# A change to a kernel

A Trainium2 kernel in Tile for eight cores. Each change is traced through the code before it is run; then its result is given, and at the end why.

## The inputs

From the reference program:

~~~python
D_MODEL = 1024
BATCH = 1
SEQ = 512
DEPTH = 1
DEC_BATCH = 1
DEC_SEQ = 1024
PAST_LEN = 128
D_MIX = D_MODEL
D_HYENA = D_MIX // 2
D_RET = D_MIX - D_HYENA
HYENA_ORDER = 2
N_RET_HEADS = 4
RET_HEAD_DIM = D_RET // N_RET_HEADS
RET_CHUNK = 128
D_FF = 2816
FILT_EMB = 33
FILT_BANDS = (FILT_EMB - 1) // 2
FILT_HIDDEN = 64
ROPE_BASE = 10000.0
NORM_EPS = 1e-6
HYENA_TARGET = 1e-2
FAST_DECAY_PCT = 0.3
SLOW_DECAY_PCT = 1.5
D_IN = (HYENA_ORDER + 1) * D_HYENA + 4 * D_RET
kernel_name = 'hybrid_hyena_retention_encoder'
~~~

The reference program's inputs, by name, type and shape, before any split over the cores:

~~~text
x_prompt: bfloat16 [1, 512, 1024]
x_sample: bfloat16 [1, 1024, 1024]
ffn1_pre_g: bfloat16 [1, 1024]
ffn1_w1: bfloat16 [1, 1024, 2816]
ffn1_w3: bfloat16 [1, 1024, 2816]
ffn1_w2: bfloat16 [1, 2816, 1024]
ffn1_post_g: bfloat16 [1, 1024]
mix_pre_g: bfloat16 [1, 1024]
w_in: bfloat16 [1, 1024, 3584]
short_w: bfloat16 [1, 3, 1536]
short_b: bfloat16 [1, 1536]
filt_w1: bfloat16 [1, 33, 64]
filt_b1: bfloat16 [1, 64]
filt_w2: bfloat16 [1, 64, 64]
filt_b2: bfloat16 [1, 64]
filt_w3: bfloat16 [1, 64, 64]
filt_b3: bfloat16 [1, 64]
filt_w4: bfloat16 [1, 64, 2048]
filt_freq: bfloat16 [1, 64]
hyena_bias: bfloat16 [1, 2, 512]
ret_log_decay_f: bfloat16 [1, 4]
ret_log_decay_b: bfloat16 [1, 4]
w_out: bfloat16 [1, 1024, 1024]
mix_post_g: bfloat16 [1, 1024]
ffn2_pre_g: bfloat16 [1, 1024]
ffn2_w1: bfloat16 [1, 1024, 2816]
ffn2_w3: bfloat16 [1, 1024, 2816]
ffn2_w2: bfloat16 [1, 2816, 1024]
ffn2_post_g: bfloat16 [1, 1024]
~~~

## The kernel

This version passes the check below. Parts that the changes do not touch are left out, as marked.

~~~python
import math
from contextlib import ExitStack
import ml_dtypes
import numpy as np
import concourse.bass as bass
import concourse.tile as tile
from concourse import mybir
from concourse.libnrt import ArmIdentity
from concourse.kernels.custom_comms.operand import get_peer_info
from concourse.kernels.custom_comms.mesh import (
    tile_mesh_allgather_device,
    tile_mesh_alltoall_device,
)
BF = mybir.dt.bfloat16
I32 = mybir.dt.int32
F32 = mybir.dt.float32
AF = mybir.ActivationFunctionType
OP = mybir.AluOpType
GROUPS = [list(range(8))]
EPS = 1e-6
D = 1024
FF = 2816
NFT = FF // 128
NT = 192
ALL8 = ("core_a", "core_b", "hbm")
MAGIC = 12582912.0
LNEXP = "natural_log_exp_and_others"
ACT = mybir.EngineType.Activation
def input_shard_spec():
    return {
        "x_prompt": (None, ALL8, None),
        "x_sample": (None, ALL8, None),
        "hyena_bias": (None, None, ALL8),
        "ret_log_decay_f": (None, ("core_a", "core_b")),
        "ret_log_decay_b": (None, ("core_a", "core_b")),
    }
def _bf(a):
    return np.ascontiguousarray(np.asarray(a, dtype=np.float32).astype(ml_dtypes.bfloat16))
def _f32(a):
    return np.ascontiguousarray(np.asarray(a, dtype=np.float32))
def _dft(L):
    H = L // 2
# ... lines 43 to 50 left out
    T = H // 128
    def pack(ms):
        a = np.stack(ms)
        return a.reshape(4, T, 128, H).transpose(2, 0, 1, 3).reshape(128, 4 * T * H)
    return pack([m[o] for o in order]), pack([m[o].T for o in order])
def _tables():
# ... lines 57 to 71 left out
        be = (np.cos(phi) - np.sin(phi)).reshape(-1, 128)
# ... lines 73 to 78 left out
    for j in range(6):
        L = 1024 if j < 4 else 512
# ... lines 81 to 113 left out
def kernel(tc, ins, outs):
    nc = tc.nc
    pid = nc.partition_id()
    PE, V, S, G, SP = nc.tensor, nc.vector, nc.scalar, nc.gpsimd, nc.sync
# ... lines 118 to 120 left out
    with order, stack, nc.allow_non_contiguous_dma(reason="small vectors"):
        P = stack.enter_context(tc.sbuf_pool(name="persist", bufs=1))
        W = stack.enter_context(tc.sbuf_pool(name="wts", bufs=8))
        N = stack.enter_context(tc.sbuf_pool(name="norm", bufs=2))
        psA = stack.enter_context(tc.psum_pool(name="psA", bufs=4))
        psM = stack.enter_context(tc.psum_pool(name="psM", bufs=3))
        psS = stack.enter_context(tc.psum_pool(name="psS", bufs=1))
        def mmt(shape, dt=F32):
            return psM.tile(shape, dt, name="mm", tag="m")
        def flt(shape, dt=F32):
            return psS.tile(shape, dt, name="fl", tag="s")
        def acct(shape):
            return psA.tile(shape, F32, name="acc", tag="a")
        def sst(shape=(128, NT)):
            return psS.tile(list(shape), F32, name="ss", tag="s")
        def wt(shape):
            return W.tile(shape, BF, name="w", tag="w")
        xs = P.tile([128, D], BF, name="xs", tag="xs")
        xp = P.tile([64, D], BF, name="xp", tag="xp")
        mats = P.tile([128, 768], BF, name="mats")
        ident, anti, swp, ones, mean10, mean7 = (mats[:, i * 128 : (i + 1) * 128] for i in range(6))
        A = stack.enter_context(tc.sbuf_pool(name="act", bufs=4))
        class Ffn:
            def __init__(self, nm, wt):
                self.wt = wt
                self.w1 = ins[nm + "_w1"][0].rearrange("(k p) f -> p k f", p=128)
                self.w3 = ins[nm + "_w3"][0].rearrange("(k p) f -> p k f", p=128)
                self.w2 = ins[nm + "_w2"][0].rearrange("(f p) d -> p f d", p=128)
                self.xg = self.rs = None
                self.Y = [acct([128, 2, NT]) for _ in range(4)]
                self.pend = []
                self.w = {}
            def down(self):
                f, a, w2c, j = self.pend.pop(0)
                for dk in range(8):
                    PE.matmul(
                        self.Y[dk // 2][:, dk % 2, :],
                        w2c[:, j, dk * 128 : (dk + 1) * 128],
                        a[:],
                        start=(f == 0 and dk % 2 == 0),
                        stop=(f == NFT - 1),
                        skip_group_check=True,
                    )
            def load(self, c, part):
                if part == 0:
                    self.w[c] = [self.wt([128, 8, 256]), self.wt([128, 8, 256]), self.wt([128, 2, D])]
                if part < 2:
                    src = (self.w1, self.w3)[part][:, :, c * 256 : (c + 1) * 256]
                else:
                    src = self.w2[:, 2 * c : 2 * c + 2, :]
                SP.dma_start(out=self.w[c][part][:], in_=src)
            def chunk(self, c):
                if c not in self.w:
                    for part in range(3):
                        self.load(c, part)
                for j in range(2):
                    self.tile(c, j)
            def tile(self, c, j):
                w1c, w3c, w2c = self.w[c]
                ps = mmt([128, 2, NT])
                for i, w in enumerate((w1c, w3c)):
                    for k in range(8):
                        PE.matmul(ps[:, i, :], w[:, k, j * 128 : (j + 1) * 128], self.xg[:, k, :], start=(k == 0), stop=(k == 7))
                t1 = A.tile([128, NT], F32, name="t1", tag="t1")
                V.tensor_tensor(t1[:], ps[:, 0, :], self.rs[:], OP.mult)
                s = A.tile([128, NT], BF, name="s", tag="s")
                S.activation(s[:], t1[:], AF.Silu)
                a = A.tile([128, NT], BF, name="a", tag="a")
                V.tensor_tensor(a[:], ps[:, 1, :], s[:], OP.mult)
                self.pend.append((2 * c + j, a, w2c, j))
                if len(self.pend) > 2:
                    self.down()
            def finish(self):
                preload(self.pend[-1][1])
                for dk in range(8):
                    for f, a, w2c, j in self.pend:
                        PE.matmul(
                            self.Y[dk // 2][:, dk % 2, :],
                            w2c[:, j, dk * 128 : (dk + 1) * 128],
                            a[:],
                            start=False,
                            stop=(f == NFT - 1),
                            skip_group_check=True,
                        )
        gst0 = P.tile([8, 128], BF, name="gst0")
        gst = P.tile([40, 128], BF, name="gst")
        gst2 = P.tile([16, 128], BF, name="gst2")
        brow = P.tile([1, 192], BF, name="brow")
        ctab = P.tile([128, 486], F32, name="ctab")
        rot = ctab[:, 0:384].rearrange("p (a b) -> p a b", a=2)
        coef, misc, sel = ctab[:, 384:420], ctab[:, 420:422], ctab[:, 422:486]
        lgt = P.tile([128, 2], BF, name="lgt")
        hbr = P.tile([1, 2, 64], BF, name="hbr")
        wst = ExitStack()
        W1 = wst.enter_context(tc.sbuf_pool(name="wts1", bufs=13))
        Q = wst.enter_context(tc.sbuf_pool(name="filt", bufs=1))
        win = Q.tile([128, 12, 64], F32, name="win")
        zf = Q.tile([66, 2, 768], BF, name="zf", tag="gp")
        fw1 = Q.tile([66, 128], BF, name="fw1")
        fw2 = Q.tile([128, 128], BF, name="fw2")
        fw3 = Q.tile([128, 128], BF, name="fw3")
        fw4 = Q.tile([128, 2, 256], BF, name="fw4")
        def wt1(shape):
            return W1.tile(shape, BF, name="w1", tag="w1")
# ... lines 225 to 232 left out
        epsb = P.tile([128, 1], F32, name="epsb")
        one1 = P.tile([128, 1], F32, name="one1")
        dum = P.tile([128, 1], F32, name="dum")
# ... lines 236 to 241 left out
        wz = P.tile([128, 512], BF, name="wz", tag="sq")
# ... lines 243 to 248 left out
        def later(out, in_):
            tiny.append((out, in_))
# ... lines 251 to 274 left out
        G.dma_start(out=ctab[:], in_=tab["ctab"][bass.ds(pid, 1), :, :].rearrange("o p a -> (o p) a"))
        G.dma_start(out=win[:], in_=tab["win"][bass.ds(pid, 1), :, :].rearrange("o p (a b) -> (o p) a b", a=12))
# ... lines 277 to 283 left out
        xT = P.tile([128, 8, NT], F32, name="xT")
        idf = P.tile([128, 128], F32, name="idf")
        onef = P.tile([128, 128], F32, name="onef")
        G.memset(onef[:], 1.0)
        G.tensor_copy(idf[:], ident)
        gT = P.tile([128, 72], F32, name="gT")
# ... lines 290 to 292 left out
        def rstd_row(out, x, floor):
            l = N.tile([128, NT], F32, name="ln", tag="ln")
            S.activation(l[:], x, AF.Ln, bias=floor)
            S.activation(out, l[:], AF.Exp, scale=-0.5)
        def preload(like):
            with tc.manual_schedule(engines={ACT}):
                S.copy(dum[0 : like.shape[0], :], like[:, 0:1])
                S.preload_act_table_set(LNEXP)
        def tok_sums(ss, sq, k):
            PE.matmul(ss[:], mean10, sq[:, k, :], start=(k == 0), stop=(k == 7))
        def rms(ss, tagn):
            rs = P.tile([128, NT], F32, name="rs" + tagn)
            es = P.tile([128, NT], F32, name="es" + tagn)
            rstd_row(rs[:], ss, epsb[:])
            V.tensor_scalar(es[:], ss, EPS, EPS, OP.add, OP.mult)
            return rs, es
        def first_norm():
            xg = P.tile([128, 8, NT], BF, name="xg1", tag="xg")
            sq = P.tile([128, 8, NT], BF, name="sq1", tag="sq")
            ss = sst()
            for k in range(8):
                ps = psA.tile([128, NT], BF, name="tp", tag="a") if k % 2 else mmt([128, NT], BF)
# ... lines 315 to 325 left out
        def prenorm(x, gcol, tagn):
            xg = P.tile([128, 8, NT], BF, name="xg" + tagn, tag="xg")
            sq = P.tile([128, 8, NT], BF, name="sq" + tagn, tag="sq")
# ... lines 329 to 338 left out
        def postnorm(Y, x, g, es, tagn):
            sq = P.tile([128, 8, NT], BF, name="sqp" + tagn, tag="sq")
# ... lines 341 to 347 left out
            sc = N.tile([128, NT], F32, name="sc", tag="sc")
            if es is not None:
                x2 = N.tile([128, NT], F32, name="x2", tag="x2")
# ... lines 351 to 354 left out
            for k in range(8):
                t = N.tile([128, NT], F32, name="t", tag="t")
# ... lines 357 to 360 left out
        lg = P.tile([128, 2], F32, name="lg")
        g05 = P.tile([128, 16], F32, name="g05")
        frq = P.tile([128, 1], F32, name="frq")
        bfr = P.tile([128, 3], F32, name="bfr")
        dsc = P.tile([128, 9, 64], BF, name="dsc")
        TS = P.tile([128, 1920], BF, name="TS", tag="xs")
        TP = P.tile([64, 960], BF, name="TP", tag="xp")
        KT = P.tile([128, 2, 2, 12, 64], BF, name="KT")
        FW = P.tile([128, 10240], BF, name="FW")
        def fview(t, T):
            base, H = (0, 512) if T == 4 else (8192, 256)
            return t[:, base : base + 4 * T * H].rearrange("p (m t h) -> p m t h", m=4, t=T)
        sdg = [wt([128, 6, 256]) for _ in range(2)]
        def side():
# ... lines 375 to 385 left out
            for s in range(9):
                G.tensor_scalar(dsc[:, s, :], sel[:], gT[:, 56 + s : 57 + s], None, OP.mult)
            src = [zf[:, 0, :], zf[:, 1, :]]
            h3 = None
            for li, w in enumerate((fw1, fw2, fw3)):
                yield
                y = Q.tile([128, 768], F32, name="fy", tag="fy")
                for c in range(2):
                    ps = flt([128, 384])
                    for i in range(2):
                        PE.matmul(ps[:], w[:], src[i][:, c * 384 : (c + 1) * 384], start=(i == 0), stop=(i == 1))
                    S.activation(y[:, c * 384 : (c + 1) * 384], ps[:], AF.Identity, bias=bfr[:, li : li + 1], scale=frq[:])
                kk = Q.tile([128, 768], F32, name="fk", tag="fk")
# ... lines 399 to 401 left out
                hi = Q.tile([128, 768], BF, name="fhi", tag="fhi%d" % (li % 2))
                if li < 2:
                    S.activation(kk[:], y[:], AF.Sin, scale=two_pi)
                    lo = Q.tile([128, 768], BF, name="flo", tag="flo")
                    S.activation(hi[:], y[:], AF.Sin, scale=two_pi)
                    V.tensor_tensor(lo[:], kk[:], hi[:], OP.subtract)
                    src = [hi[:], lo[:]]
                else:
                    S.activation(hi[:], y[:], AF.Sin, scale=two_pi)
                    h3 = hi
            yield
            hw = Q.tile([128, 12, 4, 64], BF, name="hw", tag="hw")
            ab = Q.tile([128, 12, 256], BF, name="ab", tag="ab")
            for j in range(6):
                if j == 3:
                    yield
                ps = flt([128, 2, 4, 64])
                PE.matmul(ps[:].rearrange("p a b c -> p (a b c)"), h3[:, j * 128 : (j + 1) * 128], fw4[:].rearrange("p a b -> p (a b)"), start=True, stop=True)
# ... lines 420 to 424 left out
            for (j0, j1, sc) in ((0, 8, 1.0 / 4096), (8, 12, 1.0 / 2048)):
                yield
                ss = sst((128, 2))
                for u in range(2):
# ... lines 429 to 437 left out
                rn = Q.tile([128, 2], F32, name="rn", tag="rn")
                V.reciprocal(rn[:], ss[:])
                V.tensor_scalar(rn[:], rn[:], sc, None, OP.mult)
                dgr = Q.tile([128, 256], F32, name="dgr", tag="dgr")
# ... lines 442 to 445 left out
                rnw = Q.tile([128, 256], F32, name="rnw", tag="rnw")
# ... lines 447 to 452 left out
                V.memset(row[:, :, 1, :], 0.0)
            yield
            gp = Q.tile([128, 12, 2, 2, 64], BF, name="gp", tag="gp")
            hv = hw[:].rearrange("p j (o d) c -> p j o d c", d=2)
# ... lines 457 to 463 left out
        for c in range(11):
            if c + 4 < 11:
                for part in range(3):
                    ffn1.load(c + 4, part)
            if c == 6:
                for i in range(5):
                    SP.dma_start(out=FW[:, i * 2048 : (i + 1) * 2048], in_=tab["dft_f"][:, i * 2048 : (i + 1) * 2048])
            for j in range(2):
                ffn1.tile(c, j)
                if c >= 1:
                    next(steps, None)
        for _ in steps:
            pass
        ffn1.finish()
        postnorm(ffn1.Y, xT, g05[:, 0:8], es1[:], "1")
        xg2, rs2, es2 = prenorm(xT, 16, "2")
        for (T, j0, kt0) in ((4, 0, 0), (2, 4, 8)):
            fv = fview(FW, T)
            for eo in range(2):
                for kt in range(T):
                    ps = mmt([128, 2, 2, 128])
                    for pm in range(2):
                        for nt in range(T):
                            PE.matmul(
                                ps[:, pm].rearrange("p a b -> p (a b)"),
                                fv[:, 2 * pm + eo, nt, kt * 128 : (kt + 1) * 128],
                                sdg[(eo + pm) % 2][:, j0 + nt, :],
                                start=(nt == 0),
                                stop=(nt == T - 1),
                            )
                    ki = kt0 + eo * T + kt
                    m = A.tile([128, 2, 192], F32, name="mk", tag="mk", bufs=2)
                    S.mul(m[:, 0, 0:128], ps[:, 1, 0], coef[:, 3 * ki + 1 : 3 * ki + 2])
                    S.mul(m[:, 1, 0:128], ps[:, 1, 1], coef[:, 3 * ki + 2 : 3 * ki + 3])
                    for ri in range(2):
                        V.scalar_tensor_tensor(
                            KT[:, ri, :, ki, :],
                            ps[:, 0, ri].rearrange("p (o c) -> p o c", o=2),
                            coef[:, 3 * ki + ri : 3 * ki + ri + 1],
                            m[:, ri, 0:128].rearrange("p (o c) -> p o c", o=2),
                            OP.mult,
                            OP.add,
                        )
        wst.close()
        mst = ExitStack()
        M = mst.enter_context(tc.sbuf_pool(name="mix", bufs=1, reuse_waits="tile"))
        IW = M.tile([128, 10240], BF, name="IW")
        win_ = ins["w_in"][0].rearrange("(k p) c -> p k c", p=128)
        sendH = M.tile([128, 8, 576], BF, name="sendH", tag="c1")
        recvH = M.tile([128, 8, 576], BF, name="recvH", tag="c2")
        rs2b = rs2[:].unsqueeze(1).broadcast_to([128, 2, NT])
        xst = ExitStack()
        WX = xst.enter_context(tc.sbuf_pool(name="wtsx", bufs=7, reuse_waits="tile"))
        def win_cols(c0):
            if 1536 <= c0 < 1536 + 7 * 256:
                w = WX.tile([128, 8, 256], BF, name="wx", tag="wx")
            else:
                w = wt([128, 8, 256])
            SP.dma_start(out=w[:], in_=win_[:, :, c0 : c0 + 256])
            return w
        def proj(w, j):
            ps = acct([128, NT])
            for k in range(8):
                PE.matmul(ps[:], w[:, k, j * 128 : (j + 1) * 128], xg2[:, k, :], start=(k == 0), stop=(k == 7))
            return ps
        hw_ = [win_cols(c * 256) for c in range(6)]
        for i in range(5):
            SP.dma_start(out=IW[:, i * 2048 : (i + 1) * 2048], in_=tab["dft_i"][:, i * 2048 : (i + 1) * 2048])
        rw = [win_cols(1536 + c * 256) for c in range(8)]
        for m in range(12):
            ps = proj(hw_[m // 2], m % 2)
            pr = m % 4
            V.tensor_tensor(
                sendH[:, 2 * pr : 2 * pr + 2, (m // 4) * NT : (m // 4 + 1) * NT],
                ps[:].unsqueeze(1).broadcast_to([128, 2, NT]),
                rs2b,
                OP.mult,
            )
        tile_mesh_alltoall_device(tc, recvH[:], sendH[:], replica_groups=GROUPS)
        nlb = A.tile([128, 1], F32, name="nlb", tag="nlb", bufs=1)
        V.tensor_scalar(nlb[:], lg[:, 1:2], -1.0, None, OP.mult)
        for (tl, np_, w, off, sh, col) in ((TS, 128, 960, 896, 64, 0), (TP, 64, 960, 448, 32, 1)):
            m = misc[0:np_, col : col + 1]
            bb = A.tile([128, 2], F32, name="bb", tag="bb%d" % col, bufs=1)
            V.tensor_scalar(bb[:, 0:1], lg[:, 0:1], misc[:, col : col + 1], None, OP.mult)
            V.tensor_scalar(bb[:, 1:2], nlb[:], misc[:, col : col + 1], None, OP.mult)
            a0, a1 = off - sh, off + np_
            for c0 in range(0, tl.shape[1], 960):
                io = W.tile([128, 1024], F32, name="io", tag="w")
                io = io[0:np_, 0:960]
                G.iota(io, [[1, 960]], base=c0 - off, channel_multiplier=-1, allow_small_or_imprecise_dtypes=True)
                e0, e1 = min(max(a0 - c0, 0), 960), min(max(a1 - c0, 0), 960)
                o = tl[:, c0 : c0 + 960]
                if e0 > 0:
                    S.activation(o[:, 0:e0], io[:, 0:e0], AF.Exp, scale=nlb[0:np_, :], bias=bb[0:np_, 1:2])
                if e1 < 960:
                    S.activation(o[:, e1:960], io[:, e1:960], AF.Exp, scale=lg[0:np_, 0:1], bias=bb[0:np_, 0:1])
                if e1 > e0:
                    d = A.tile([128, 2, 192], F32, name="dd", tag="mk", bufs=2)
                    d1, d2 = d[0:np_, 0, 0 : e1 - e0], d[0:np_, 1, 0 : e1 - e0]
                    V.tensor_scalar(d1, io[:, e0:e1], m, 0.0, OP.add, OP.max)
                    V.tensor_scalar(d2, io[:, e0:e1], m, 0.0, OP.add, OP.min)
                    V.tensor_scalar(d2, d2, nlb[0:np_, :], None, OP.mult)
                    V.scalar_tensor_tensor(d1, d1, lg[0:np_, 0:1], d2, OP.mult, OP.add)
                    S.activation(o[:, e0:e1], d1, AF.Exp)
        sendR = M.tile([128, 8, 640], BF, name="sendR", tag="c3")
        recvR = M.tile([128, 8, 640], BF, name="recvR")
        G.memset(sendR[64:128, :, 512:640], 0.0)
        rt = M.tile([128, 4, NT], F32, name="rt", tag="rt")
        V.tensor_tensor(rt[:, 0], rot[:, 0], rs2[:], OP.mult)
        V.tensor_tensor(rt[:, 1], rot[:, 1], rs2[:], OP.mult)
        for i in range(2):
            V.scalar_tensor_tensor(rt[:, 2 + i], rt[:, i], 128.0**-0.5, rs2[:], OP.mult, OP.mult)
        def rot_in(qk, h):
            ps = proj(rw[2 * qk + h // 2], h % 2)
            ab2 = A.tile([128, 2, NT], BF, name="rab", tag="rab", bufs=3)
            V.tensor_tensor(ab2[:], ps[:].unsqueeze(1).broadcast_to([128, 2, NT]), rt[:, 2 * qk : 2 * qk + 2], OP.mult)
            return ab2
        def rot_out(qk, h, ab2):
            ps2 = mmt([128, NT])
            PE.matmul(ps2[:], ident, ab2[:, 0], start=True, stop=False)
            PE.matmul(ps2[:], swp, ab2[:, 1], start=False, stop=True)
            if qk == 0:
                S.copy(sendR[:, 2 * h : 2 * h + 2, 0:64], ps2[:, 0:128].rearrange("p (a b) -> p a b", a=2))
                S.copy(sendR[:, 2 * h : 2 * h + 2, 64:96], ps2[:, 128:192].rearrange("p (a b) -> p a b", a=2))
            else:
                S.copy(sendR[:, 2 * h : 2 * h + 2, 192:384], ps2[:].unsqueeze(1).broadcast_to([128, 2, NT]))
        prev = None
        for qk in range(2):
            for h in range(4):
                cur = (qk, h, rot_in(qk, h))
                if prev:
                    rot_out(*prev)
                prev = cur
        rot_out(*prev)
        wv = rw[4:6]
        for (o, n, c0, np_) in ((0, 128, 384, 128), (128, 64, 512, 64)):
            ps = mmt([128, 512])
            for hh in range(2):
                for k in range(8):
                    PE.matmul(
                        ps[0:np_, hh * 256 : hh * 256 + 256], xg2[:, k, o : o + n], wv[hh][:, k, :], start=(k == 0), stop=(k == 7)
                    )
            for pr in range(2):
                S.copy(
                    sendR[0:np_].rearrange("p (h a) f -> p h a f", a=2)[:, :, pr, c0 : c0 + 128],
                    ps[0:np_, :].rearrange("p (h e) -> p h e", h=4),
                )
        for h in range(4):
            ps = proj(rw[6 + h // 2], h % 2)
            t1 = A.tile([128, NT], F32, name="t1", tag="t1")
            V.tensor_tensor(t1[:], ps[:], rs2[:], OP.mult)
            S.activation(sendR[:, 2 * h : 2 * h + 2, 96:160], t1[:, 0:128].rearrange("p (a b) -> p a b", a=2), AF.Silu)
            S.activation(sendR[:, 2 * h : 2 * h + 2, 160:192], t1[:, 128:192].rearrange("p (a b) -> p a b", a=2), AF.Silu)
        tile_mesh_alltoall_device(tc, recvR[:], sendR[:], replica_groups=GROUPS)
        wo = []
        wout = ins["w_out"][0].rearrange("(k p) d -> p k d", p=128)
        for i in range(4):
            w = wt([128, 2, D])
            SP.dma_start(out=w[:], in_=wout[:, 2 * i : 2 * i + 2, :])
            wo.append(w)
        xst.close()
        H = mst.enter_context(tc.sbuf_pool(name="hy", bufs=1, reuse_waits="tile"))
        uA = M.tile([128, 2, 3, 772], BF, name="uA", tag="c1")
        uS, uP = uA[:, :, :, 0:514], uA[:, :, :, 514:772]
        rv = recvH[:].rearrange("p r (i t) -> p r i t", i=3)
        for (t, Hf, o, n) in ((uS, 512, 0, 128), (uP, 256, 128, 64)):
            G.memset(t[:, :, :, 0:1], 0.0)
            G.tensor_copy(t[:, 0, :, Hf + 1], rv[:, 4, :, o])
            G.tensor_copy(t[:, 1, :, Hf + 1], rv[:, 3, :, o + n - 1])
            for i in range(3):
                V.tensor_copy(t[:, 0, i, 1 : Hf + 1].rearrange("p (r a) -> p r a", r=4), rv[:, 0:4, i, o : o + n])
                c = i * NT + o
                back = recvH[:, 7:3:-1, c + n - 1 : c - 1 : -1] if c > 0 else recvH[:, 7:3:-1, c + n - 1 :: -1]
                V.tensor_copy(t[:, 1, i, 1 : Hf + 1].rearrange("p (r a) -> p r a", r=4), back)
        Z = M.tile([128, 12, 192], BF, name="Z")
        sendY = M.tile([128, 8, NT], BF, name="sendY", tag="c3")
        recvY = M.tile([128, 8, NT], BF, name="recvY", tag="c2")
        sendO = M.tile([128, 8, 96], BF, name="sendO")
        recvO = M.tile([128, 8, 96], BF, name="recvO")
        def shortconv(T):
            u = uS if T == 4 else uP
            z0 = 0 if T == 4 else 8
            for ab_ in range(2):
                for i0 in range(0, T, 2):
                    ps = mmt([128, 2, 192])
                    for i in (i0, i0 + 1):
                        pv = ps[:, i - i0]
                        PE.matmul(pv, ones[0:1, :], brow[:], start=(i == i0), stop=False, skip_group_check=True)
                        for s in range(3):
                            b = i * 128 + (s if ab_ == 0 else 2 - s)
                            for i3 in range(3):
                                PE.matmul(
                                    pv[:, i3 * 64 : i3 * 64 + 64],
                                    u[:, ab_, i3, b : b + 128],
                                    dsc[:, 3 * i3 + s, :],
                                    start=False,
                                    stop=(s == 2),
                                    skip_group_check=True,
                                )
                    z = z0 + ab_ * T + i0
                    S.copy(Z[:, z : z + 2, :], ps[:])
        def fold(T, a, b):
            sd = H.tile([128, 2, T, 64], BF, name="sd", tag="sdz%d" % T)
            V.tensor_tensor(sd[:, 0], a, b, OP.add)
            V.tensor_tensor(sd[:, 1], a, b, OP.subtract)
            return sd
        def hyena(T, sd):
            z0, kt0 = (0, 0) if T == 4 else (8, 8)
            fv, iv = fview(FW, T), fview(IW, T)
            psum = acct if T == 4 else flt
            for o in range(2):
                pk = []
                both = flt([128, 2, 2 * T, 64]) if T == 2 else None
                for pm in range(2):
                    ps = both[:, pm] if T == 2 else acct([128, 2 * T, 64])[:]
                    for eo in range(2):
                        for kt in range(T):
                            for nt in range(T):
                                PE.matmul(
                                    ps[:, eo * T + kt, :],
                                    fv[:, 2 * pm + eo, nt, kt * 128 : (kt + 1) * 128],
                                    sd[:, (eo + pm) % 2, nt, :],
                                    start=(nt == 0),
                                    stop=(nt == T - 1),
                                )
                    if T == 4:
                        b = H.tile([128, 2 * T, 64], BF, name="pm", tag="pm%d" % pm)
                        S.copy(b[:], ps)
                        pk.append(b[:])
                        yield
                if T == 2:
                    b = H.tile([128, 2, 2 * T, 64], BF, name="pmb", tag="pmb")
                    S.copy(b[:], both[:])
                    pk = [b[:, 0], b[:, 1]]
                    yield
                kr, ki = KT[:, 0, o, kt0 : kt0 + 2 * T, :], KT[:, 1, o, kt0 : kt0 + 2 * T, :]
                t = H.tile([128, 4, 2 * T, 64], BF, name="tk", tag="tk%d" % T, bufs=1)
                y = H.tile([128, 2, 2 * T, 64], BF, name="yk", tag="yk%d" % T, bufs=1)
                V.tensor_tensor(t[:, 0], pk[0], kr, OP.mult)
                V.tensor_tensor(t[:, 3], pk[0], ki, OP.mult)
                if T == 4:
                    yield
                V.tensor_tensor(t[:, 1], pk[1], ki, OP.mult)
                V.tensor_tensor(y[:, 0], t[:, 0], t[:, 1], OP.add)
                V.tensor_tensor(t[:, 2], pk[1], kr, OP.mult)
                V.tensor_tensor(y[:, 1], t[:, 2], t[:, 3], OP.subtract)
                yield
                ps = psum([128, 2, T, 64])
                n = 0
                for pm in range(2):
                    for sa in range(2):
                        eo = (sa + pm) % 2
                        for nt in range(T):
                            for kt in range(T):
                                PE.matmul(
                                    ps[:, sa, nt, :],
                                    iv[:, 2 * pm + eo, kt, nt * 128 : (nt + 1) * 128],
                                    y[:, pm, eo * T + kt, :],
                                    start=(n == 0),
                                    stop=(pm == 1 and kt == T - 1),
                                    skip_group_check=True,
                                )
                                n += 1
                e = H.tile([128, T, 64], BF, name="ev", tag="ev%d" % T)
                S.copy(e[:], ps[:, 0])
                yield
                yy = H.tile([128, 2, T, 64], BF, name="yy", tag="yy%d" % T)
                V.tensor_tensor(yy[:, 0], ps[:, 1], e[:], OP.add)
                V.scalar_tensor_tensor(yy[:, 1], ps[:, 1], -1.0, e[:], OP.mult, OP.add)
                yv = yy[:].rearrange("p a t c -> p (a t) c")
                gate = Z[:, z0 : z0 + 2 * T, 64 * (o + 1) : 64 * (o + 2)]
                if o == 0:
                    zz = H.tile([128, 2 * T, 64], BF, name="zz", tag="zz%d" % T)
                    V.tensor_tensor(zz[:], yv, gate, OP.mult)
                    sd = fold(T, zz[:, 0:T], zz[:, T : 2 * T])
                else:
                    zz = H.tile([128, 2 * T, 2, 64], BF, name="zd", tag="zd%d" % T, bufs=1)
                    for u in range(2):
                        V.tensor_tensor(zz[:, :, u, :], yv, gate, OP.mult)
                yield
            if T == 2:
                both = flt([128, 2, 2, 128])
            for ab_ in range(2):
                ps = acct([128, 4, 128])[:] if T == 4 else both[:, ab_]
                for i in range(T):
                    PE.matmul(
                        ps[:, i if ab_ == 0 else T - 1 - i, :],
                        zz[:, ab_ * T + i].rearrange("p a b -> p (a b)"),
                        ident if ab_ == 0 else anti,
                        start=True,
                        stop=True,
                    )
                if T == 4:
                    S.copy(sendY[:, 4 * ab_ : 4 * ab_ + 4, 0:128], ps)
            if T == 2:
                S.copy(sendY[:, :, 128:192], both[:].rearrange("p a i (r t) -> p (a i r) t", r=2))
            yield
        class Ret:
            def __init__(self, T):
                big = T == 4
                self.n, self.kv = (64, 128) if big else (32, 64)
                self.q0, self.k0, self.v0 = (0, 192, 384) if big else (64, 320, 512)
                self.g0, self.c0 = (96, 0) if big else (160, 64)
                self.tab = TS if big else TP
                self.big = big
                self.sc, self.sm = {}, {}
                self.o = None
            def score(self, r):
                n, kv = self.n, self.kv
                ps = flt([kv, 8, n]) if not self.big and r % 2 else mmt([kv, 8, n])
                PE.matmul(ps[:], recvR[:, r, self.k0 : self.k0 + kv], recvR[:, :, self.q0 : self.q0 + n], start=True, stop=True)
                self.sc[r] = ps
            def mask(self, r):
                n, kv = self.n, self.kv
                sm = H.tile([kv, 8, n], BF, name="sm", tag="sm%d" % n, bufs=3)
                c0 = (7 - r) * kv
                m = self.tab[:, c0 : c0 + 8 * kv].rearrange("p (a b) -> p a b", b=kv)[:, :, 0:n]
                src = self.sc.pop(r)
                if r % 2:
                    b = H.tile([kv, 8, n], BF, name="sb", tag="sb%d" % n, bufs=2)
                    S.copy(b[:], src[:])
                    src = b
                V.tensor_tensor(sm[:], src[:], m, OP.mult)
                self.sm[r] = sm
            def out(self, r):
                if self.o is None:
                    self.o = mmt([128, 8 * self.n])
                PE.matmul(
                    self.o[:],
                    recvR[0 : self.kv, r, self.v0 : self.v0 + 128],
                    self.sm.pop(r)[:].rearrange("p a b -> p (a b)"),
                    start=(r == 0),
                    stop=(r == 7),
                )
            def square(self):
                n = self.n
                self.sq = H.tile([128, 8 * n], BF, name="rsq", tag="rsq%d" % n)
                S.activation(self.sq[:], self.o[:], AF.Square)
            def norm(self):
                n = self.n
                ss = flt([128, 8 * n])
                PE.matmul(ss[:], mean7, self.sq[:], start=True, stop=True)
                self.sd = rsd[:, 0:512] if self.big else rsd[:, 512:768]
                S.activation(self.sd, ss[:], AF.Ln, bias=epsb[:])
                S.activation(self.sd, self.sd, AF.Exp, scale=-0.5)
            def gate(self):
                n = self.n
                og = H.tile([128, 8 * n], BF, name="rog", tag="rog%d" % n)
                V.tensor_tensor(og[:], self.o[:], self.sd, OP.mult)
                V.tensor_tensor(
                    sendO[:, :, self.c0 : self.c0 + n],
                    og[:].rearrange("p (a b) -> p a b", a=8),
                    recvR[:, :, self.g0 : self.g0 + n],
                    OP.mult,
                )
        rsd = M.tile([128, 768], F32, name="rsd", tag="rt")
        yR = M.tile([128, 4, NT], BF, name="yR")
        yT = M.tile([128, 4, NT], BF, name="yT")
        with tc.manual_schedule(engines={mybir.EngineType.PE, mybir.EngineType.DVE, ACT}):
            sds = {}
            for T in (4, 2):
                shortconv(T)
                z0 = 0 if T == 4 else 8
                sds[T] = fold(T, Z[:, z0 : z0 + T, 0:64], Z[:, z0 + T : z0 + 2 * T, 0:64])
                if T == 4:
                    preload(sendR[:, 0, 96:192])
            h4, h2 = hyena(4, sds[4]), hyena(2, sds[2])
            rS, rP = Ret(4), Ret(2)
            do = {"4": lambda: next(h4), "2": lambda: next(h2)}
            plan = (
                "4 4 s0 s1 2 4 4 m0 m1 2 o0 s2 4 o1 s3 m2 4 m3 2 o2 s4 4 4 2 m4 o3 s5 2 4 4 m5 o4 s6 2 4 m6 o5 s7 4 2 4 m7 2 2 "
            )
            for w in plan.split():
                if w in do:
                    do[w]()
                else:
                    {"s": rS.score, "m": rS.mask, "o": rS.out}[w[0]](int(w[1]))
            tile_mesh_alltoall_device(tc, recvY[:], sendY[:], replica_groups=GROUPS)
            rP.score(0)
            rP.score(1)
            rS.out(6)
            rS.out(7)
            rP.mask(0)
            rS.square()
            rP.mask(1)
            rP.score(2)
            rS.norm()
            rP.mask(2)
            for r in range(3, 8):
                rP.score(r)
                rP.out(r - 3)
                rP.mask(r)
            rS.gate()
            for r in range(5, 8):
                rP.out(r)
            rP.square()
            rP.norm()
            V.tensor_copy(yT[0:64], recvY[0:64].rearrange("p (k a) f -> p k a f", a=2)[:, :, 0, :])
            V.tensor_copy(yT[64:128], recvY[64:128].rearrange("p (k a) f -> p k a f", a=2)[:, :, 1, :])
            rP.gate()
            tile_mesh_alltoall_device(tc, recvO[:], sendO[:], replica_groups=GROUPS)
            ry = recvO[:].rearrange("p (h a) f -> p h a f", a=2)
            for (o, n, c0) in ((0, 64, 0), (64, 32, 128)):
                V.tensor_copy(yR[:, :, c0 : c0 + 2 * n].rearrange("p h (a b) -> p h a b", a=2), ry[:, :, :, o : o + n])
            Y2 = [acct([128, 2, NT]) for _ in range(4)]
            for k, dk in [(k, dk) for k in range(4) for dk in range(8)] + [(k, dk) for dk in range(8) for k in range(4, 8)]:
                PE.matmul(
                    Y2[dk // 2][:, dk % 2, :],
                    wo[k // 2][:, k % 2, dk * 128 : (dk + 1) * 128],
                    yT[:, k, :] if k < 4 else yR[:, k - 4, :],
                    start=(k == 0 and dk % 2 == 0),
                    stop=(k == 7),
                    skip_group_check=True,
                )
        mst.close()
        F = stack.enter_context(tc.sbuf_pool(name="fin", bufs=1, reuse_waits="tile"))
        postnorm(Y2, xT, gT[:, 24:32], None, "m")
        xg3, rs3, es3 = prenorm(xT, 32, "3")
        ffn2 = Ffn("ffn2", wt)
        ffn2.xg, ffn2.rs = xg3, rs3
        xts = F.tile([128, D], F32, name="xts")
        xtp = F.tile([64, D], F32, name="xtp")
        est = F.tile([128, 2], F32, name="est")
        ep = sst((128, 2))
        PE.transpose(ep[:, 0:1], es3[0:1, 0:128], idf[0:1, 0:1])
        PE.transpose(ep[0:64, 1:2], es3[0:1, 128:192], idf[0:1, 0:1])
        V.tensor_copy(est[:, 0:1], ep[:, 0:1])
        V.tensor_copy(est[0:64, 1:2], ep[0:64, 1:2])
        for c in range(11):
            ffn2.chunk(c)
            if c < 2:
                ps = flt([128, 512])
                for k in range(4):
                    PE.transpose(ps[:, k * 128 : (k + 1) * 128], xT[:, 4 * c + k, 0:128], idf[:])
                V.tensor_copy(xts[:, c * 512 : (c + 1) * 512], ps[:])
                ps = flt([64, 512])
                for k in range(4):
                    PE.transpose(ps[:, k * 128 : (k + 1) * 128], xT[:, 4 * c + k, 128:192], idf[:])
                S.copy(xtp[:, c * 512 : (c + 1) * 512], ps[:])
        ffn2.finish()
        home = {(a.node_id_4, a.logical): a.pa for a in (ArmIdentity(k, n=512) for k in range(512))}
        sF = F.tile([128, D], BF, name="sF")
        pF = F.tile([64, D], BF, name="pF")
        oS = F.tile([128, 8, D], BF, name="oS")
        oP = F.tile([64, 8, D], BF, name="oP")
        for r in range(8):
            V.tensor_scalar(oS[:, r, :], xts[:], 0.0, None, OP.mult)
            S.mul(oP[:, r, :], xtp[:], 0.0)
        Y, gl = ffn2.Y, g05[:, 8:16]
        gY = P.tile([128, 8, NT], BF, name="gY", tag="xg")
        sqf = P.tile([128, 8, NT], BF, name="sqf", tag="sq")
        ssf = sst((128, 2))
        for b in range(4):
            S.activation(sqf[:, 2 * b : 2 * b + 2, :], Y[b][:], AF.Square)
            for k in (2 * b, 2 * b + 1):
                if k in (3, 7):
                    S.activation(gY[:, k, :], Y[b][:, k % 2, :], AF.Copy, scale=gl[:, k : k + 1])
                else:
                    V.tensor_scalar(gY[:, k, :], Y[b][:, k % 2, :], gl[:, k : k + 1], None, OP.mult)
                PE.matmul(ssf[:, 0:1], sqf[:, k, 0:128], mean10[:, 0:1], start=(k == 0), stop=(k == 7), skip_group_check=True)
                PE.matmul(ssf[0:64, 1:2], sqf[:, k, 128:192], mean10[:, 0:1], start=False, stop=(k == 7), skip_group_check=True)
        scf = F.tile([128, 2], F32, name="scf")
        for i, n in ((0, 128), (1, 64)):
            V.tensor_tensor(scf[0:n, i : i + 1], ssf[0:n, i : i + 1], est[0:n, i : i + 1], OP.add)
            S.activation(scf[0:n, i : i + 1], scf[0:n, i : i + 1], AF.Ln)
            S.activation(scf[0:n, i : i + 1], scf[0:n, i : i + 1], AF.Exp, scale=-0.5)
        with tc.collective(replica_groups=GROUPS, shared_outs=[oS[:], oP[:]], sems=3) as cc:
            pieces = []
            for h in range(2):
                psf = mmt([128, 512], BF)
                for k in range(4):
                    PE.transpose(psf[:, k * 128 : (k + 1) * 128], gY[:, 4 * h + k, 0:128], ident)
                c = slice(h * 512, (h + 1) * 512)
                V.scalar_tensor_tensor(sF[:, c], psf[:], scf[:, 0:1], xts[:, c], OP.mult, OP.add)
                pieces.append((oS, sF, h * 512, (h + 1) * 512))
            ppf = mmt([64, D], BF)
            for k in range(8):
                PE.transpose(ppf[:, k * 128 : (k + 1) * 128], gY[:, k, 128:192], ident)
            V.scalar_tensor_tensor(pF[:], ppf[:], scf[0:64, 1:2], xtp[:], OP.mult, OP.add)
            pieces.append((oP, pF, 0, D))
            for arm in tc.SwitchCoreId([mybir.EngineType.Pool], n=512):
                r = arm.logical % 8
                me = (arm.node_id_4, arm.logical)
                to = get_peer_info(arm.pa, home[(arm.node_id_4, arm.logical - r)])
                for i, (o, src, c0, c1) in enumerate(pieces):
                    cc.remote_dma(
                        o[:, r, c0:c1], src[:, c0:c1], remote_sem=cc.sems[i],
                        pid=to.peer_pid, routing_id=to.peer_routing_id, dma_engine_mask=to.peer_dma_mask,
                    )
                if r == 0:
                    inc = 0
                    for q in range(8):
                        src_pa = home[(arm.node_id_4, arm.logical + q)]
                        inc += get_peer_info(src_pa, arm.pa).peer_dma_mask.bit_count()
                    for i, (o, src, c0, c1) in enumerate(pieces):
                        cc.wait_inc(cc.sems[i], inc, acquire=[o[:, :, c0:c1]])
        ov = outs[1][0].rearrange("(r p) d -> p r d", p=128)
        for h in range(2):
            SP.dma_start(out=ov[:, :, h * 512 : (h + 1) * 512], in_=oS[:, :, h * 512 : (h + 1) * 512])
        SP.dma_start(out=outs[0][0].rearrange("(r p) d -> p r d", p=64), in_=oP[:])
~~~

## The check

Each version is built for the chip and then run in the instruction-level simulator with its race detector on. The run must end, and the outputs must be finite and agree with the reference within bounds. A version can fail by a data race, a semaphore race, a deadlock, NaN or inf, wrong values, a read of memory that it has not written, or a refusal by the build. The simulator fills memory that was never written with NaN and refuses most reads of bytes that still belong to an earlier tile. Tile gives a tile its slot at its first write; tiles of one tag take their slots in the order in which the code first writes them, while other ready work may be reordered; a deadlock over slots is found when the kernel is built.

## Change 1, to the kernel above

~~~diff
--- before.py
+++ after.py
@@ -663,6 +663,7 @@
                                 )
                     z = z0 + ab_ * T + i0
                     S.copy(Z[:, z : z + 2, :], ps[:])
+                    yield
         def fold(T, a, b):
             sd = H.tile([128, 2, T, 64], BF, name="sd", tag="sdz%d" % T)
             V.tensor_tensor(sd[:, 0], a, b, OP.add)
@@ -780,11 +781,13 @@
                 c0 = (7 - r) * kv
                 m = self.tab[:, c0 : c0 + 8 * kv].rearrange("p (a b) -> p a b", b=kv)[:, :, 0:n]
                 src = self.sc.pop(r)
+                eng = V
                 if r % 2:
+                    eng = G
                     b = H.tile([kv, 8, n], BF, name="sb", tag="sb%d" % n, bufs=2)
                     S.copy(b[:], src[:])
                     src = b
-                V.tensor_tensor(sm[:], src[:], m, OP.mult)
+                eng.tensor_tensor(sm[:], src[:], m, OP.mult)
                 self.sm[r] = sm
             def out(self, r):
                 if self.o is None:
@@ -821,19 +824,24 @@
         yR = M.tile([128, 4, NT], BF, name="yR")
         yT = M.tile([128, 4, NT], BF, name="yT")
         with tc.manual_schedule(engines={mybir.EngineType.PE, mybir.EngineType.DVE, ACT}):
-            sds = {}
-            for T in (4, 2):
-                shortconv(T)
-                z0 = 0 if T == 4 else 8
-                sds[T] = fold(T, Z[:, z0 : z0 + T, 0:64], Z[:, z0 + T : z0 + 2 * T, 0:64])
-                if T == 4:
-                    preload(sendR[:, 0, 96:192])
-            h4, h2 = hyena(4, sds[4]), hyena(2, sds[2])
+            first = lambda T, z: fold(T, Z[:, z : z + T, 0:64], Z[:, z + T : z + 2 * T, 0:64])
+            for _ in shortconv(4):
+                pass
+            sc2 = shortconv(2)
+            next(sc2)
+            h4 = hyena(4, first(4, 0))
+            preload(sendR[:, 0, 96:192])
+            next(h4)
+            next(h4)
+            next(sc2)
             rS, rP = Ret(4), Ret(2)
+            rS.score(0)
+            rS.score(1)
+            next(h4)
+            next(h4)
+            h2 = hyena(2, first(2, 8))
             do = {"4": lambda: next(h4), "2": lambda: next(h2)}
-            plan = (
-                "4 4 s0 s1 2 4 4 m0 m1 2 o0 s2 4 o1 s3 m2 4 m3 2 o2 s4 4 4 2 m4 o3 s5 2 4 4 m5 o4 s6 2 4 m6 o5 s7 4 2 4 m7 2 2 "
-            )
+            plan = "m0 m1 4 2 o0 s2 o1 s3 m3 4 2 m2 4 4 2 o2 s4 o3 s5 m5 4 4 2 m4 4 2 o4 s6 o5 s7 m7 4 2 m6 4 2 o6 o7 2 2"
             for w in plan.split():
                 if w in do:
                     do[w]()
@@ -842,21 +850,23 @@
             tile_mesh_alltoall_device(tc, recvY[:], sendY[:], replica_groups=GROUPS)
             rP.score(0)
             rP.score(1)
-            rS.out(6)
-            rS.out(7)
+            rS.square()
             rP.mask(0)
-            rS.square()
             rP.mask(1)
             rP.score(2)
+            rP.score(3)
             rS.norm()
             rP.mask(2)
-            for r in range(3, 8):
-                rP.score(r)
-                rP.out(r - 3)
-                rP.mask(r)
-            rS.gate()
-            for r in range(5, 8):
+            rP.mask(3)
+            for r in range(0, 8, 2):
                 rP.out(r)
+                rP.out(r + 1)
+                if r < 4:
+                    for q in (r + 4, r + 5):
+                        rP.score(q)
+                        rP.mask(q)
+                if r == 2:
+                    rS.gate()
             rP.square()
             rP.norm()
             V.tensor_copy(yT[0:64], recvY[0:64].rearrange("p (k a) f -> p k a f", a=2)[:, :, 0, :])
~~~

### Trace

1. The hunks in order.
 - `shortconv`: a `yield` after `S.copy(Z[:, z : z + 2, :], ps[:])` makes it a generator. It touches Z and psM tag "m" (3 slots).
 - `Ret.mask`: odd r multiplies on G instead of V. It touches `sb`, the mask table and `sm` (tag "sm64" or "sm32", 3 slots each).
 - Start of the manual block: shortconv, fold and the first four steps of h4 are unrolled by hand, with `preload`, `rS.score(0)` and `rS.score(1)` between them.
 - The plan string is new. Odd masks come before even ones, and o6 and o7 move into it.
 - Tail after the recvY exchange: `rP.score(3)` now stands before `rS.norm()`, `rP.mask(3)` stands after it, and outs go in pairs. It touches psM tag "m", psS tag "s" (one slot) and "sm32".

2. shortconv as a generator. For T=4, ab_ is 0 and 1 and i0 is 0 and 2, so there are four yields; `for _ in shortconv(4): pass` runs all of them and Z tiles 0 to 7 are written. For T=2 there are two yields, at z = 8 and z = 10. The first `next(sc2)` writes Z 8 and 9; the second writes Z 10 and 11, because the yield follows the copy. Is Z complete before each fold? `first(4, 0)` is evaluated as an argument after the whole T=4 loop. `first(2, 8)` stands after the second `next(sc2)`. Both folds read written bytes.

3. Generator counts. hyena(4) yields 2 (pm) + 1 + 1 + 1 + 1 = 6 for each o, twice, plus 1 at the end: 13. The unrolled code takes four steps: two before `next(sc2)` and two after the scores. The plan's "4" words number 1 (after m1), 1 (after m3), 2, 2, 1, 1 (after m7), 1 (after m6) = 9, and 4 + 9 = 13. hyena(2) yields 4 + 4 + 1 = 9, and the plan has seven "2" words plus the closing "2 2" = 9. No StopIteration arises and sendY is written in full before its exchange.

4. G in `mask`. For odd r, `src = b`, an SBUF bf16 tile filled by `S.copy(b[:], src[:])`. The operands of `eng.tensor_tensor(sm[:], src[:], m, OP.mult)` are then sb, TS/TP and sm, all in SBUF. The Trainium skill's PSUM page bars GpSimd from PSUM; this instruction has no PSUM operand there. Even r reads PSUM and stays on V. The operand choice is legal.

5. psM and sm64 during the plan. Score 0 and score 1 hold two "m" slots after the shortconv tiles are copied out. m0 and the copy of m1 free them, and o0 opens `rS.o` in the third. s2 and s3 take the two others, freed by m2 and by the copy of m3, both standing before s4. The same holds for s4/s5 with m5/m4, and for s6/s7 with m7/m6.
 For sm64 the first-write order is m0, m1, m3, m2, m5, m4, m7, m6. m2 takes m0's slot (o0 earlier), m5 takes m1's (o1 earlier), m4 takes m2's (o2 earlier), m7 takes m3's (o3 earlier), and m6 takes m4's (o4 earlier). Every release precedes its taker in program order, so this part runs.

6. psS during the plan. h2's `both` tiles are the only users of tag "s", since `rS` is big and its scores use `mmt`. Each `both` is copied by S in the same step or, for the inverse transform, read by S and V within the next step before the following flt. The last `both` is copied to sendY before the final yield. The slot can be free when the tail starts.

7. sm32 in the tail. Masks 0, 1, 2 fill three slots; mask(3) needs mask 0's slot, which `rP.out(0)` frees, and that stands later in the code. Does this lock? The late writer is `G.tensor_tensor`. G is not among the manual engines, and out(0) on PE needs only mask 0 and `rP.o`. mask(3)'s `S.copy` writes `sb32` (two slots, holding only b1), so ACT is not held by sm32. G merely waits for PE. mask(4) on V needs mask 1's slot, which out(1) frees, and out(1) does not need mask(4). Taken alone this closes, provided PE reaches out(0).

8. Does PE reach out(0)? The one-slot tag "s" in the tail needs a walk. The allocator is `psS = ... bufs=1`, and `flt` always uses `tag="s"`. The takers in code order:
 - `rP.score(1)`: `ps = flt([kv, 8, n]) if not self.big and r % 2 else mmt(...)`; r = 1 on rP takes flt. Its only reader is the `S.copy(b[:], src[:])` in `rP.mask(1)`, which stands before score(3).
 - `rP.score(3)`: r = 3 is also flt, so it takes the slot after that copy. Its only reader is the `S.copy` in `rP.mask(3)`.
 - `rS.norm()`: `ss = flt([128, 8 * n])`, then `PE.matmul(ss[:], mean7, ...)`, `S.activation(self.sd, ss[:], AF.Ln, ...)` and the Exp.
 - `rP.mask(2)`, then `rP.mask(3)`.
 So `ss` needs the slot of score(3), freed only by mask(3)'s `S.copy`.

9. Can that copy run before the Ln? The block is `tc.manual_schedule(engines={PE, DVE, ACT})`, so ACT keeps the written order: Square, copy of mask(1), Ln, Exp, copy of mask(3). The Trainium skill's PSUM page also states that ScalarE's queue is strict FIFO. The cycle:
 - the PE matmul into `ss` waits for the release of score(3)'s tile;
 - that release waits for the ACT copy in mask(3);
 - that copy stands behind Ln on ACT;
 - Ln reads `ss` and waits for the PE matmul.
 PE cannot step past it either: out(0) and everything after is behind the mean7 matmul on the manual PE queue. Could `ss` take its slot ahead of score(3)? Tiles of one tag are first written in code order, and score(3) also stands first on PE. Nothing else frees the slot.

10. Comparison with the removed code: there only `rP.score(2)` stood between mask(1) and `rS.norm()`, and r = 2 uses `mmt`, so the single slot was empty when `ss` asked for it. Score(3) came after `rS.norm()` and mask(3) directly followed its out. The new order moves one flt producer ahead of norm while leaving its consumer behind it.

11. Remaining tail: in the new loop, score(5) and norm for rP use flt after masks that stand earlier, and score(4) and score(6) use mmt slots freed by earlier even masks. score(7) follows mask(5). All of them stand behind the blocked matmul and do not matter further.

12. Weighing: the generator counts, Z coverage, engine legality and sm slots hold. The cycle of steps 8 and 9 is independent of timing, because both sides lie on queues kept in written order and the tag has one slot. No earlier fault appears in the printed lines. The forecast is a deadlock over the psS slot, found while the kernel is built.

Verdict before the run: it deadlocks (chance of passing: 3 in 100).

### Result

The version deadlocked.

~~~text
concourse.bass_interp.DeadlockException: Deadlock detected!
Tile w_2845 (needed by I-2848, InstDMACopy from kernel.py::171) is waiting for a slot of tag 'w' (without tag= or offset=, a tile's tag is its name) of pool 'wts' (bufs=8); all of that tag's slots are held by w_1875, w_1877, w_1879, w_1881, w_2780, w_2781, w_2782, w_2844.
Tile fl_2558 (needed by I-2559, InstMatmult from kernel.py::809) is waiting for a slot of tag 's' of pool 'psS' (bufs=1); all of that tag's slots are held by fl_2556.
If the tiles on a line above must be live at the same time, raise bufs= for their tag or give some of them another tag.
Core 0, ins I-2560, InstActivation from kernel.py::811 deadlocked waiting for instruction I-2559, InstMatmult from kernel.py::809 to complete in instruction I-2560
Core 0, ins I-2561, InstActivation from kernel.py::812 deadlocked waiting for instruction I-2560, InstActivation from kernel.py::811 to complete in instruction I-2561
Core 0, ins I-2566, InstTensorCopy from kernel.py::788 deadlocked waiting for instruction I-2561, InstActivation from kernel.py::812 to start in instruction I-2566
Core 0, ins I-2567, InstTensorTensor from kernel.py::790 deadlocked waiting for instruction I-2566, InstTensorCopy from kernel.py::788 to complete in instruction I-2567
Core 0, ins I-2569, InstMatmult from kernel.py::795 deadlocked waiting for instruction I-2559, InstMatmult from kernel.py::809 to start in instruction I-2569
Core 0, ins I-2570, InstMatmult from kernel.py::795 deadlocked waiting for instruction I-2569, InstMatmult from kernel.py::795 to start in instruction I-2570
Core 0, ins I-2572, InstMatmult from kernel.py::776 deadlocked waiting for instruction I-2569, InstMatmult from kernel.py::795 to start in instruction I-2572
Core 0, ins I-2572, InstMatmult from kernel.py::776 deadlocked waiting for instruction I-2570, InstMatmult from kernel.py::795 to start in instruction I-2572
[cut]
~~~

## Trying a fix

Steps 8 and 9 found it: fl_2558 is `ss` of `rS.norm()`, fl_2556 is score(3), I-2559 the mean7 matmul, I-2560 the Ln, and I-2566 the copy of mask(3). The w_2845 line is only later work. A repair must put score(3) behind the Ln; moving one line does so.

~~~diff
--- before.py
+++ after.py
@@ -855,6 +855,6 @@
             rP.mask(1)
             rP.score(2)
+            rS.norm()
             rP.score(3)
-            rS.norm()
             rP.mask(2)
             rP.mask(3)
~~~

`ss` now takes the slot after the copy of mask(1), and score(3) takes it after the Ln, which ACT runs before the copy of mask(3). Score(5), score(7) and the last norm follow earlier copies. The late sm32 writers, masks 3, 5 and 7, sit on G and wait for out(0), out(2) and out(4), none of which needs them. The two `sb32` slots and three psM slots also turn over. A fault hidden behind the deadlock remains the main risk. Chance of passing: 85 in 100.

The patched version passed the check.

The run confirms that the cycle is gone and the later masks do not lock; the patched version was not run on a chip. The patch cures the fault for the check and gives up only score(3) standing ahead of the mean7 matmul. "A repair must put score(3) behind the Ln" is false: writing `rP.mask(3)` before `rS.norm()` would break the cycle too, since its copy would then stand ahead of the Ln.

## Why change 1 failed

The rule comes from the code: the tag "s" of `psS` has one slot, so a tile's last reader has to be written before anything on its engine that waits for the next taker, because `tc.manual_schedule` keeps PE, DVE and ACT in written order. Before the change `rP.score(3)` came after `rS.norm()`, so the slot was free when `ss` asked for it.

On a chip. The build stops while the instructions are being ordered, so no program exists and nothing reaches a chip.

The trace in hindsight. Steps 8 and 9 decided it, and they hold.

Three side remarks are inexact. Step 1 says that odd masks come before even ones, yet the plan opens with m0 before m1. Step 6 calls the `both` tiles the only users of tag "s", but h2's inverse tile `ps = psum([128, 2, T, 64])` is also a `flt` tile. In step 10, the out that mask(3) directly followed in the removed loop was `rP.out(0)`, not out(3). The recount agrees: 13 "4" steps and 9 "2" steps.

The patched version also settles step 7. With mask(3) still ahead of out(0), the "sm32" slots and the multiply on G do not lock. It likewise passes with the generator counts, the plan and the loop of step 11 unchanged. The wait on tag 'w' was not predicted; it is gone with the cycle, which fits a consequence of it. No step rested on left-out lines.

To carry over. When instructions are reordered inside a manual schedule, list the takers of each tag in the new order, the one-slot tags first. For each taker that needs the slot of an earlier tile, check that no reader of that earlier tile stands, on its engine, behind something that waits for the taker, directly or through another engine. A reader written later than the taker is harmless when neither it nor anything ahead of it on its engine is the taker or waits for it in that way.
